# A change to a kernel

A Trainium2 kernel in raw Bass. Each change is traced through the code before it is run; then its result is given, and at the end why.

## The inputs

From the reference program:

~~~python
D_MODEL = 2048
BATCH = 1
SEQ = 256
DEPTH = 1
DEC_BATCH = 8
DEC_SEQ = 4
PAST_LEN = 2048
PAGE_SIZE = 128
N_HEADS = 16
N_KV_HEADS = 4
HEAD_DIM = 64
Q_GROUP = N_HEADS // N_KV_HEADS
ATTN_WIDTH = N_HEADS * HEAD_DIM
KV_WIDTH = N_KV_HEADS * HEAD_DIM
WINDOW = 128
ATTN_BLOCK = 128
ROPE_THETA = 10000.0
POOL_WINDOWS = (2, 4, 8, 16)
N_POOL_GROUPS = 4
POOL_WIDTH = D_MODEL // 2
POOL_GROUP = POOL_WIDTH // N_POOL_GROUPS
POOL_OUT_GROUP = D_MODEL // N_POOL_GROUPS
POOL_HIST = max(POOL_WINDOWS) - 1
IN_WIDTH = ATTN_WIDTH + 2 * KV_WIDTH + POOL_WIDTH + 2 * D_MODEL
PEER_HEADS = 8
N_KEYS = 128
N_EXPERTS = N_KEYS * N_KEYS
D_KEY = 256
HALF_KEY = D_KEY // 2
PEER_TOPK = 16
PEER_CHUNK = 128
ALPHA = (2.0 * DEPTH) ** 0.25
BETA = (8.0 * DEPTH) ** -0.25
LN_EPS = 1e-5
NEG_INF = -1e30
kernel_name = 'hybrid_pool_swa_peer_decode_step'
_drawn_inputs = setup_inputs
def setup_inputs(seed: int = 0) -> dict:
    key = jax.random.key(seed)
    ks = jax.random.split(key, 24)
    f32 = jnp.float32
    buf = min(WINDOW, PAST_LEN)
    nrm = lambda k, shape, scale: jax.random.normal(k, shape, f32) * scale
    return {
        'x_prompt': nrm(ks[0], (BATCH, SEQ, D_MODEL), 1.0),
        'x_sample': nrm(ks[1], (DEC_BATCH, DEC_SEQ, D_MODEL), 1.0),
        'cache_k': nrm(ks[2], (DEC_BATCH, buf, N_KV_HEADS, HEAD_DIM), 1.0),
        'cache_v': nrm(ks[3], (DEC_BATCH, buf, N_KV_HEADS, HEAD_DIM), 1.0),
        'state_pool': nrm(ks[4], (DEC_BATCH, POOL_HIST, POOL_WIDTH), 1.0),
        'w_in': nrm(ks[5], (D_MODEL, IN_WIDTH), D_MODEL ** -0.5),
        'b_in': nrm(ks[6], (IN_WIDTH,), 0.02),
        'attn_sinks': nrm(ks[7], (N_HEADS,), 0.5),
        'w_attn_br': nrm(ks[8], (ATTN_WIDTH, D_MODEL), ATTN_WIDTH ** -0.5),
        'w_pool': nrm(ks[9], (N_POOL_GROUPS, POOL_GROUP, POOL_OUT_GROUP), POOL_GROUP ** -0.5),
        'pool_scale': 1.0 + nrm(ks[10], (N_POOL_GROUPS, POOL_OUT_GROUP), 0.1),
        'w_out': nrm(ks[11], (D_MODEL, D_MODEL), BETA * D_MODEL ** -0.5),
        'ln1_g': 1.0 + nrm(ks[12], (D_MODEL,), 0.02),
        'ln1_b': nrm(ks[13], (D_MODEL,), 0.02),
        'w_query': nrm(ks[14], (D_MODEL, PEER_HEADS * D_KEY), D_MODEL ** -0.5),
        'sub_keys': nrm(ks[15], (PEER_HEADS, 2, N_KEYS, HALF_KEY), HALF_KEY ** -0.5),
        'peer_u': nrm(ks[16], (N_EXPERTS, D_MODEL), D_MODEL ** -0.5),
        'peer_v': nrm(ks[17], (N_EXPERTS, D_MODEL), BETA),
        'ln2_g': 1.0 + nrm(ks[18], (D_MODEL,), 0.02),
        'ln2_b': nrm(ks[19], (D_MODEL,), 0.02),
    }
def setup_inputs(seed=0):
    import zlib
    import numpy as np
    out = dict(_drawn_inputs(seed))
    spreads = {}
    factors = {'b_in': 2.763, 'attn_sinks': 8.0, 'ln2_g': 2.841, 'ln2_b': 2.912}
    for name, (base, spread) in spreads.items():
        noise = np.random.default_rng([zlib.crc32(name.encode()), seed]).standard_normal(out[name].shape)
        drawn = base * np.exp(spread * noise) if base else spread * noise
        out[name] = __import__('jax').numpy.asarray(drawn.astype(out[name].dtype))
    for name, factor in factors.items():
        out[name] = (out[name] * factor).astype(out[name].dtype)
    return out
~~~

## The kernel

This version passes the check below. Parts that the changes do not touch are left out, as marked.

~~~python
from contextlib import ExitStack
import numpy as np
import concourse.bass as bass
from concourse import mybir
F32 = mybir.dt.float32
F32R = mybir.dt.float32r
U32 = mybir.dt.uint32
ALU = mybir.AluOpType
ACT = mybir.ActivationFunctionType
AX_X = mybir.AxisListType.X
P = 128
D = 2048
# ... lines 13 to 15 left out
T = SEQ + NS
# ... lines 17 to 25 left out
ALPHA = 2.0 ** 0.25
EPS = 1e-5
NEG = -1e30
SCALE = HD ** -0.5
KT = D // P
HU = KT * P // 2
CH = 3
NHALF = 2 * PH
PHASES = {"u": (8, 1), "kv": (4, 1), "q": (8, 1), "gates": (32, 1), "pool": (2, 8), "attn": (8, 2),
          "out": (16, 1), "query": (16, 1), "peer_u": (128, 1), "peer_v": (128, 2)}
UNIT0, OUT0 = {}, {}
_u = _o = 0
for _name, (_n, _k) in PHASES.items():
    UNIT0[_name], OUT0[_name] = _u, _o
    _u += _n
    _o += _n * _k
UNITS = _u
ACT_EV0 = {"u": 0, "kv": 8, "q": 12, "gates": 20, "query": 52, "peer_u": 68}
# ... lines 44 to 51 stand in the diff
TG = TOKS * 8
ROT = (0, 1, 3, 4)
KEY_BANK = (2, 5)
TW = T + 8
CONST = {}
_c = 0
for _name, _n in (("ident", 128), ("cos", T), ("sin", T), ("mask", 2 * WIN), ("smask", WIN + NS),
                  ("ratio", PG * 16), ("iota", 128)):
    CONST[_name] = (_c, _c + _n)
    _c += _n
CONSTS = _c
VEC = {}
_c = 0
for _name, _n in (("b_in", 52), ("scale", 16), ("sink", 16), ("ssink", 4), ("g1", 16), ("b1", 16),
                  ("g2", 16), ("b2", 16)):
    VEC[_name] = (_c, _c + _n)
    _c += _n
VECS = _c
def const_table():
# ... lines 71 to 73 left out
    put("ident", np.eye(P))
# ... lines 75 to 105 left out
def layer(nc, xT, w_in, w_pool, w_attn, w_out, w_query, keysT, peer_u, peer_v, vecs, consts,
# ... lines 107 to 109 left out
    with ctx:
        def sb(name, shape, dt=F32):
            return ctx.enter_context(nc.sbuf_tensor(name, shape, dt))
        def sem(name):
            return ctx.enter_context(nc.semaphore(name))
# ... lines 115 to 124 left out
        ones = sb("ones", [P, P])
# ... lines 126 to 148 left out
        GG, o_front = carve(0, 32, T)
# ... lines 150 to 157 left out
        SIN = GG[:, 20:24, :].rearrange("p a t -> p (a t)").rearrange("p (a n) -> p a n", a=8)
        UOUT = GG[:, 30, 0:8 * NS]
        HOUT = GG[:, 31, 0:8 * HIST]
# ... lines 161 to 179 left out
        SQ = GG[:, 26:28, :]
        SUMF, SQF, FIRST, VAR, RS0, MEAN = (GG[:, n, :] for n in (22, 23, 24, 25, 28, 31))
# ... lines 182 to 190 left out
        LV, o = carve(o, CH, TOPK)
        LI, o = carve(o, CH, TOPK)
        X1, o = carve(o, CH, PH, TOPK)
        X2, o = carve(o, CH, PH, TOPK)
        GA, o = carve(o, CH, PH, TOPK)
        I1, o = carve(o, CH, PH, TOPK)
        I2, o = carve(o, CH, PH, TOPK)
        CS1, o = carve(o, CH, PH, 1)
        AB, o_ab = carve(o_st, 2, 8, T)
        GB, o_ab = carve(o_ab, 2, WITH, 8 * TG)
        assert o_ab == head
        I1T, o_ab = carve(max(o, o_ab + 6 * TOKS * P), T)
        I2T, o_ab = carve(o_ab, T)
        GS, o_ab = carve(o_ab, TOKS, P)
        ps = ctx.enter_context(nc.psum_tensor("ps", [P, 8, 512], F32))
        SB4 = ps[:, 2:6, :]
        TB = ps[:, 6, :]
        OB = ps[:, 7, :]
# ... lines 209 to 214 stand in the diff
            return cst[:, CONST[name][0]:CONST[name][1]]
        def V(name):
            return vec[:, VEC[name][0]:VEC[name][1]]
        loaded = [sem(f"half_loaded_{n}") for n in range(4)]
        hi_ready, lo_ready = sem("hi_ready"), sem("lo_ready")
        outs_done = sem("outs_done")
        ev_act, ev_dve = sem("evicted_by_act"), sem("evicted_by_dve")
        x_loaded = [sem(f"x_loaded_{n}") for n in range(4)]
        vec_in = sem("vec_in")
        x_hi, x_lo = sem("x_hi_ready"), sem("x_lo_ready")
        consts_in, caches_in, state_in, keys_in, x_again = (
            sem(n) for n in ("consts_in", "caches_in", "state_in", "keys_in", "x_again"))
        d_split, k_rope, q_rope = sem("pooled_split"), sem("k_rotated"), sem("q_rotated")
        q_side = sem("sample_q_side_by_side")
        dve = sem("dve_order")
        v_turned, v_copied = sem("v_turned"), sem("v_copied")
        sc_cache, sc_copied, sc_turned = sem("s_cache_scores"), sem("s_scores_copied"), sem("s_scores_turned")
        s_sm, s_exp, s_prob = sem("s_shifted"), sem("s_exp"), sem("s_probs")
# ... lines 233 to 238 left out
        ln_pe, ln_dve, n_aff, n_hi, n_lo = (sem(n) for n in (
            "ln_pe", "ln_dve", "ln_scaled", "h_hi", "h_lo"))
        n_full, y_affine = sem("h_ready"), sem("y_affine_by_dve")
        ln_mean, ln_pcentred = sem("ln_mean"), sem("ln_centred_by_pool")
        ln_centred, ln_var, ln_sqrt, y_normed = (sem(n) for n in (
            "ln_centred", "ln_variance", "ln_sqrt", "y_normed"))
# ... lines 245 to 258 left out
        def bc(ap, axis, n):
            a = ap.unsqueeze(axis)
            shape = list(a.shape)
            shape[axis] = n
            return a.broadcast_to(shape)
# ... lines 264 to 275 left out
        def gate_bank(j, t):
            return ps[:, 2 + 2 * (j % 2) + t // 2, 256 * (t % 2):256 * (t % 2) + 256].rearrange(
# ... lines 278 to 285 left out
        def norm_first(ve, own, link, n, done, take):
            def centre(e):
                ve.wait_ge(ev_dve, done + e + 1)
                ve.scalar_tensor_tensor(out=R[:, e, :], in0=TB[:, 0:T], scalar=-float(KT // 2), in1=R[:, e, :],
                                        op0=ALU.mult, op1=ALU.add).then_inc(shifted, 1)
            def add_sum(e):
# ... lines 292 to 296 left out
                if e < KT - 1:
                    marks["sum"] = own.inc(ve.tensor_tensor(SUM, SUM, R[:, e, :], ALU.add))
                else:
                    ve.tensor_tensor(SUMF, SUM, R[:, e, :], ALU.add).then_inc(ln_dve, 1)
            def add_square(e):
# ... lines 302 to 306 left out
                if e < KT - 1:
                    ve.tensor_tensor(SUMSQ, SUMSQ, SQ[:, e % 2], ALU.add).then_inc(sq_added, 1)
                else:
                    ve.tensor_tensor(SQF, SUMSQ, SQ[:, e % 2], ALU.add).then_inc(ln_dve, 1)
            def low(e):
                if n == 0:
                    ve.wait_ge(gr_hi, e + 1)
                    ve.scalar_tensor_tensor(out=bl[:, e, 0:T], in0=R[:, e, :], scalar=V("g1")[:, e:e + 1],
                                            in1=bh[:, e, 0:T].bitcast(F32), op0=ALU.mult, op1=ALU.subtract)\
                        .then_inc(gr_lo, 1)
            def finish(e):
                add_sum(e)
                add_square(e)
            marks = {}
            for e in range(2):
                take(e)
            ve.wait_ge(ev_dve, done + 2)
            ve.tensor_tensor(FIRST, R[:, 0, :], R[:, 1, :], ALU.add).then_inc(ln_dve, 1)
            for e in range(2, 4):
                take(e)
            ve.wait_ge(ln_pe, 3 * n + 1)
# ... lines 328 to 340 stand in the diff
            act.wait_ge(shifted, KT * n + e + 1)
            if e >= 2:
                act.wait_ge(sq_added, (KT - 1) * n + e - 1)
# ... lines 344 to 372 stand in the diff
                else:
                    ve.wait_ge(ln_centred, own_tiles.index(e) + 1)
                ve.tensor_tensor(R[:, e, :], R[:, e, :], RSTD, ALU.mult).then_inc(n_aff, 1)
                if e - 2 >= AFFINE:
                    affine(e - 2)
            for e in range(KT - 2, KT):
                affine(e)
        def norm_pool(pool):
            pool.wait_ge(ln_mean, 2)
# ... lines 382 to 389 stand in the diff
            pe.matmul(TB[:, 0:T], ones[:, :], FIRST, start=True, stop=True).then_inc(ln_pe, 1)
        def norm_sums(pe, n):
# ... lines 392 to 397 stand in the diff
                out = HO[c][r, P * (g // 2):P * (g // 2) + P]
                for kb, pr in enumerate(probs):
                    last = pe.matmul(out, VN[:, kb, g * HD:g * HD + HD], pr[:, g, :],
                                     start=(kb == 0), stop=(kb == len(probs) - 1))
            return last
        @block.sync
        def _(sp):
            def load(src, u0, i, j):
                for h in range(2):
                    sp.wait_ge(lo_ready, 2 * (u0 + j) + h - 3 + i * 4)
                    sp.dma_start(raw[:, j % 2, h * HU:h * HU + HU], src[:, h * HU:h * HU + HU])\
                        .then_inc(loaded[2 * (j % 2) + h], 16)
            def stream(src, u0, n, first=0):
                with sp.Fori(0, n // 2) as i:
                    for j in range(2):
                        load(src[first + 2 * i + j], u0, i, j)
            for n in range(4):
                sp.dma_start(R[:, 4 * n:4 * n + 4, :], xT[:, 4 * n:4 * n + 4, :]).then_inc(x_loaded[n], 16)
# ... lines 416 to 456 left out
            for e in range(0, KT, 2):
                if e < AFFINE:
                    sp.wait_ge(y_normed, e + 2)
                else:
                    sp.wait_ge(y_affine, e + 2 - AFFINE)
# ... lines 462 to 464 left out
        def _(pool):
            def lower_half(j, h, mark):
                pool.wait_ge(hi_ready, mark)
                s = slice(h * HU, h * HU + HU)
                pool.tensor_tensor(wl[:, j, s], raw[:, j, s], wh[:, j, s].bitcast(F32),
                                   ALU.subtract).then_inc(lo_ready, 1)
# ... lines 471 to 473 left out
            for n, (h, j) in enumerate(((0, 0), (0, 1), (1, 0), (1, 1))):
# ... lines 475 to 480 left out
        def _(act):
            def hi(phase, i, j):
# ... lines 483 to 485 left out
                for h in range(2):
                    act.wait_ge(loaded[2 * k + h], 16 * (UNIT0[phase] // 2 + (j + 1) // 2 + 1) + i * 8)
                    s = slice(h * HU, h * HU + HU)
                    act.activation(wh[:, k, s], raw[:, k, s], ACT.Copy).then_inc(hi_ready, 1)
# ... lines 490 to 499 left out
            for n in range(4):
                act.wait_ge(x_loaded[n], 16)
                act.activation(ah[:, 4 * n:4 * n + 4, :], R[:, 4 * n:4 * n + 4, :], ACT.Copy).then_inc(x_hi, 1)
                if n in (0, 1):
                    for j in range(2):
                        act.wait_ge(loaded[2 * j + n], 16)
                        s = slice(n * HU, n * HU + HU)
                        act.activation(wh[:, j, s], raw[:, j, s], ACT.Copy).then_inc(hi_ready, 1)
            act.wait_ge(vec_in, 16)
            act.activation(bh[:, :, T:T + 1], V("g1").unsqueeze(2), ACT.Copy).then_inc(gb_hi, 1)
            act.activation(bh[:, :, T + 1:T + 2], V("b1").unsqueeze(2), ACT.Copy).then_inc(gb_hi, 1)
            def ev_u(i, j):
                wait_out("u", i + j)
                bias = V("b_in")[:, bass.ds(i + j, 1)]
                act.activation(UP[:, bass.ds(i + j, 1), 16:16 + SEQ], ps[:, j:j + 1, 0:SEQ], ACT.Identity, bias=bias)
                act.activation(US[:, bass.ds(i + j, 1), :, 16:20].rearrange("p a b s -> p (a b) s"),
                               ps[:, j, SEQ:T].rearrange("p (b s) -> p b s", b=DB),
# ... lines 517 to 522 left out
            act.activation(HOUT.rearrange("p (a s) -> p a s", a=8), UP[:, :, 16 + SEQ - HIST:], ACT.Copy)\
                .then_inc(u_rows, 1)
            act.activation(UOUT.rearrange("p (a s) -> p a s", a=8 * DB),
                           US[:, :, :, 16:20].rearrange("p a b s -> p (a b) s"), ACT.Copy).then_inc(u_rows, 1)
            act.wait_ge(x_lo, 4)
            def ev_kv(i, j):
                wait_out("kv", i + j)
                act.activation(R[:, bass.ds(8 + i + j, 1), :], ps[:, j:j + 1, 0:T], ACT.Identity,
                               bias=V("b_in")[:, bass.ds(8 + i + j, 1)]).then_inc(ev_act, 1)
            def ev_q(i, j):
                wait_out("q", i + j)
                act.activation(R[:, bass.ds(i + j, 1), :], ps[:, j:j + 1, 0:T], ACT.Identity,
                               bias=V("b_in")[:, bass.ds(12 + i + j, 1)]).then_inc(ev_act, 1)
            def ev_gate(i, j):
                wait_out("gates", i + j)
                act.activation(GG[:, bass.ds(i + j, 1), :], ps[:, j % 2:j % 2 + 1, 0:T], ACT.Sigmoid,
# ... lines 539 to 548 left out
            for j in range(SAMPLE_UNITS):
                if j == 0:
                    act.wait_ge(v_turned, 1)
                    act.wait_ge(d_split, PG)
                    act.activation(VN, TB.rearrange("p (a b) -> p a b", a=2), ACT.Copy).then_inc(v_copied, 1)
                    act.activation(VS[0:NS, :], OB[0:NS, 0:KW], ACT.Copy).then_inc(v_copied, 1)
                if j == 3:
                    act.wait_ge(sc_cache, 1)
                    act.activation(CS, ps[:, 2, :].rearrange("p (a b) -> p a b", a=4), ACT.Copy)\
# ... lines 558 to 562 left out
                if j == 6:
                    act.wait_ge(s_pt, 1)
                    act.activation(CS, TB.rearrange("p (a b) -> p a b", a=4), ACT.Copy).then_inc(s_ptc, 1)
                    act.activation(SM[0:NS, 0:2, :].rearrange("p a b -> p (a b)"),
                                   ps[0:NS, 2, :], ACT.Copy).then_inc(s_ptc, 1)
                hi("gates", 0, j)
                if j == 7:
                    act.wait_ge(s_pv, 1)
                    for odd in range(2):
                        act.activation(own_rows(bh, odd), own_cols(odd), ACT.Copy).then_inc(s_oh, 1)
                ev_gate(0, j)
            def attn_out(m, c):
                act.wait_ge(h_pv, 2 * m + c + 1)
                act.activation(o_tiles(bh, m, c), HO[c].rearrange("p (a b) -> p a b", a=2), ACT.Copy)\
                    .then_inc(h_oh, 1)
            with act.Fori(0, QG) as m:
                first = SAMPLE_UNITS + HEAD_UNITS * m
                for j in range(HEAD_UNITS):
# ... lines 581 to 584 left out
                            act.activation(buf[:, :, 0:n], buf[:, :, 0:n], ACT.Exp).then_inc(h_exp, 1)
                            act.activation(SX[:, 1, 4 * c:4 * c + 4], SX[:, 1, 4 * c:4 * c + 4],
                                           ACT.Exp).then_inc(h_exp, 1)
                    if j in (3, 4, 5):
                        n = j - 3
                        act.wait_ge(h_pt, 3 * m + n + 1)
                        dst = (CS, PS[:, 0], PS[:, 1])[n]
                        act.activation(dst, TB.rearrange("p (a b) -> p a b", a=4), ACT.Copy).then_inc(h_ptc, 1)
                    hi("gates", first, j)
                    if j == 5:
                        attn_out(m, 0)
                    ev_gate(first, j)
                attn_out(m, 1)
            act.dma_start(k_shift, k_nat[:, DS:, :]).then_inc(stored, 16)
            act.dma_start(v_shift, vc[DS:, :, :]).then_inc(stored, 16)
            act.dma_start(st_shift, st_nat[:, DS:, :]).then_inc(stored, 16)
            for j in range(2):
                hi("pool", 0, j)
# ... lines 603 to 614 stand in the diff
                               bias=gb[:, l % 2, 1:2]).then_inc(ev_act, 1)
                g, b = V("g1")[:, l:l + 1], V("b1")[:, l:l + 1]
                act.wait_ge(n_aff, l + 1)
                act.activation(ah[:, l, :], R[:, l, :], ACT.Identity, scale=g, bias=b).then_inc(n_hi, 1)
                act.wait_ge(n_hi, l + 1)
                act.activation(R[:, l, :], R[:, l, :], ACT.Identity, scale=g, bias=b).then_inc(n_full, 1)
            for l in range(1, NHALF):
                hi("query", l - l % 2, l % 2)
                ev_query(l - 1)
            ev_query(NHALF - 1)
            def ev_peer(i, j):
                wait_out("peer_u", 8 * i + j)
                if j % 4 == 0:
                    act.wait_ge(a_stored[j // 4], 16 * i + 1)
                act.activation(ST[:, j // 4, j % 4, :], ps[:, j % 2, 0:T], ACT.Gelu).then_inc(ev_act, 1)
            def store_half(i, half):
                act.wait_ge(ev_act, ACT_EV0["peer_u"] + 8 * i + 4 * half + 4)
                act.dma_start(a_dram[2 * i + half], ST[:, half, :, :].rearrange("p e t -> p (e t)"))\
# ... lines 633 to 646 left out
                        store_half(i, 0)
                    ev_peer(i, j)
                store_half(i, 1)
            act.wait_ge(sc_ev, NHALF + 2)
            with act.Fori(0, BEFORE - 1) as i:
                peer_block(i)
            act.wait_ge(r_exp_in, 1)
            act.activation(CV, CV, ACT.Exp).then_inc(r_exp, 1)
            with act.Fori(BEFORE - 1, BEFORE + 1) as i:
                peer_block(i)
            with act.Fori(1, WITH) as i:
                peer_block(BEFORE + i, i - 1)
            peer_block(BEFORE + WITH, WITH - 1)
            with act.Fori(BEFORE + WITH + 1, BLOCKS) as i:
                peer_block(i)
            with act.Fori(0, 60) as i:
                for j in range(2):
                    hi("peer_v", 2 * i, j)
# ... lines 665 to 675 stand in the diff
                               bias=V("b2")[:, e:e + 1]).then_inc(y_normed, 1)
        @block.vector
        def _(ve):
            own = Tally(dve)
            def link(instruction):
                ve.wait_ge(dve, own.inc(instruction))
            for s in (h_prob, h_ol, g_ev):
                ve.sem_inc(s, 1)
            ve.memset(tiny[:, :], 0.0)
            ve.memset(ones[:, :], 1.0 / D).then_inc(ones_set, 1)
            ve.wait_ge(ones_set, 1)
            for n in range(4):
                ve.wait_ge(x_hi, n + 1)
                s = slice(4 * n, 4 * n + 4)
                ve.tensor_tensor(al[:, s, :], R[:, s, :], ah[:, s, :].bitcast(F32), ALU.subtract).then_inc(x_lo, 1)
            for n, name in enumerate(("g1", "b1")):
                ve.wait_ge(gb_hi, n + 1)
                ve.tensor_tensor(bl[:, :, T + n:T + n + 1], V(name).unsqueeze(2),
                                 bh[:, :, T + n:T + n + 1].bitcast(F32), ALU.subtract).then_inc(gb_lo, 1)
# ... lines 695 to 702 left out
            for g in range(PG):
                t = slice(2 * g, 2 * g + 2)
                src = (UP[:, t], US[:, t])
                for level in range(g + 1):
# ... lines 707 to 709 left out
                    ve.tensor_tensor(dst[0][:, :, lo:], src[0][:, :, lo:], src[0][:, :, lo - step:-step], ALU.add)
                    link(ve.tensor_tensor(dst[1][:, :, :, lo:], src[1][:, :, :, lo:],
                                          src[1][:, :, :, lo - step:-step], ALU.add))
                    src = dst
                link(ve.tensor_tensor(src[0][:, :, 16:32], src[0][:, :, 16:32], bc(ratio[:, g, :], 1, 2), ALU.mult))
                w = 1.0 / (2 << g)
                ve.scalar_tensor_tensor(out=PD[:, :, 0:SEQ], in0=src[0][:, :, 16:], scalar=w,
                                        in1=UP[:, t, 16:], op0=ALU.mult, op1=ALU.subtract)
                for k in range(2):
                    last = ve.scalar_tensor_tensor(
                        out=PD[:, k, SEQ:T].rearrange("p (b s) -> p b s", b=DB), in0=src[1][:, k, :, 16:],
                        scalar=w, in1=US[:, 2 * g + k, :, 16:], op0=ALU.mult, op1=ALU.subtract)
                link(last)
                link(ve.tensor_copy(bh[:, t, 0:T], PD))
                ve.tensor_tensor(bl[:, t, 0:T], PD, bh[:, t, 0:T].bitcast(F32), ALU.subtract).then_inc(d_split, 1)
                ve.wait_ge(d_split, g + 1)
            angles = ps[:, 4, 0:T], ps[:, 5, 0:T]
            for bank, name in zip(angles, ("cos", "sin")):
                link(ve.tensor_copy(bank, C(name)))
            def rope(a, b, t0, t1, n, done):
                cos, sin = (bc(t, 1, n) for t in angles)
                ve.tensor_tensor(t0, b, sin, ALU.mult)
                link(ve.tensor_tensor(t1, a, sin, ALU.mult))
                ve.tensor_tensor(a, a, cos, ALU.mult)
                link(ve.tensor_tensor(b, b, cos, ALU.mult))
                ve.tensor_tensor(a, a, t0, ALU.subtract)
                last = ve.tensor_tensor(b, b, t1, ALU.add)
# ... lines 737 to 745 left out
            def softmax(buf, n, sink, x, shifted):
                link(ve.tensor_reduce(SX[:, 0, x], buf[:, :, 0:n], AX_X, ALU.max))
                link(ve.tensor_tensor(SX[:, 0, x], SX[:, 0, x], sink, ALU.max))
                ve.tensor_tensor(SX[:, 1, x], sink, SX[:, 0, x], ALU.subtract).then_inc(shifted, 1)
                ve.tensor_tensor(buf[:, :, 0:n], buf[:, :, 0:n], bc(SX[:, 0, x], 2, n), ALU.subtract)\
                    .then_inc(shifted, 1)
            def divide(buf, n, x, exped, value, done):
                ve.wait_ge(exped, value)
                link(ve.tensor_reduce(SX[:, 2, x], buf[:, :, 0:n], AX_X, ALU.add))
                link(ve.tensor_tensor(SX[:, 2, x], SX[:, 2, x], SX[:, 1, x], ALU.add))
                link(ve.reciprocal(SX[:, 3, x], SX[:, 2, x]))
                ve.tensor_tensor(buf[:, :, 0:n], buf[:, :, 0:n], bc(SX[:, 3, x], 2, n), ALU.mult)\
# ... lines 758 to 780 left out
            ve.scalar_tensor_tensor(out=SM[:, :, 0:WIN], in0=TB.rearrange("p (a b) -> p a b", a=4), scalar=SCALE,
                                    in1=bc(mask[:, 0:WIN], 1, 4), op0=ALU.mult, op1=ALU.add)
            link(ve.scalar_tensor_tensor(out=SM[:, :, WIN:WIN + NS], in0=SB4[:, :, 256:256 + NS], scalar=SCALE,
                                         in1=bc(mask[:, WIN:], 1, 4), op0=ALU.mult, op1=ALU.add))
# ... lines 785 to 787 left out
            for odd in range(2):
                ve.tensor_tensor(own_rows(bl, odd), own_cols(odd), own_rows(bh, odd).bitcast(F32), ALU.subtract)\
                    .then_inc(s_ol, 1)
            join_halves(QS, lambda r, half: R[r, half:half + 1, :]).then_inc(h_q, 1)
            with ve.Fori(0, QG) as m:
                own.start(m, 2 * 6)
                sink = V("sink")[:, bass.ds(4 * m, 4)]
                for c, n in ((0, WIN), (1, 2 * WIN)):
# ... lines 796 to 798 left out
                    link(ve.scalar_tensor_tensor(
                        out=buf[:, :, 0:n], in0=SB4[:, :, 0:WIN] if c == 0 else SB4[:, :, WIN:3 * WIN],
                        scalar=SCALE, in1=bc(C("mask")[:, 2 * WIN - n:], 1, 4), op0=ALU.mult, op1=ALU.add))
# ... lines 802 to 805 left out
                for c in range(2):
                    ve.wait_ge(h_oh, 2 * m + c + 1)
                    ve.tensor_tensor(o_tiles(bl, m, c), HO[c].rearrange("p (a b) -> p a b", a=2),
                                     o_tiles(bh, m, c).bitcast(F32), ALU.subtract).then_inc(h_ol, 1)
                own.stop(QG)
            for o in range(16):
                ve.wait_ge(outs_done, OUT0["pool"] + o + 2)
                ve.scalar_tensor_tensor(out=GG[:, o, :], in0=ps[:, ROT[o % 4], 0:T], scalar=V("scale")[:, o:o + 1],
                                        in1=GG[:, o, :], op0=ALU.mult, op1=ALU.mult).then_inc(ev_dve, 1)
            ve.wait_ge(ev_dve, 16)
            with ve.Fori(0, 4) as i:
                own.start(i, 4 * 3)
                for j in range(4):
                    o = 4 * i + j
                    ve.wait_ge(outs_done, OUT0["attn"] + o + 2)
                    m = ps[:, ROT[j]:ROT[j] + 1, 0:T]
                    link(ve.tensor_tensor(m, m, GG[:, bass.ds(16 + o, 1), :], ALU.mult))
                    link(ve.tensor_tensor(m, m, GG[:, bass.ds(o, 1), :], ALU.add))
                    link(ve.tensor_copy(ah[:, bass.ds(o, 1), :], m))
                    ve.tensor_tensor(al[:, bass.ds(o, 1), :], m, ah[:, bass.ds(o, 1), :].bitcast(F32),
                                     ALU.subtract).then_inc(ev_dve, 1)
                own.stop(4)
            ve.wait_ge(x_again, 16)
            def take_out(e):
                ve.wait_ge(outs_done, OUT0["out"] + e + 2)
                ve.scalar_tensor_tensor(out=R[:, e, :], in0=R[:, e, :], scalar=ALPHA, in1=ps[:, e % 2, 0:T],
# ... lines 832 to 838 stand in the diff
            def key_scores_copy(l):
                ve.wait_ge(r_pe, l + 1)
                ve.tensor_copy(SC[:, 0:2, l, :], ps[:, KEY_BANK[l % 2], 0:256].rearrange("p (c n) -> p c n", c=2))
                ve.tensor_copy(SC[0:NS, 2, l, :], ps[0:NS, KEY_BANK[l % 2], 256:384]).then_inc(sc_ev, 1)
            def ev_query(l):
                a = ps[:, ROT[l % 4], :]
                ve.wait_ge(outs_done, OUT0["query"] + l + 2)
                if l >= 2:
                    ve.wait_ge(ev_act, ACT_EV0["query"] + l - 1)
                link(ve.tensor_copy(gb[:, l % 2, :], a[:, T:T + 2]))
                link(ve.scalar_tensor_tensor(out=QT[:, l % 2, :], in0=MEAN, scalar=gb[:, l % 2, 0:1],
                                             in1=a[:, 0:T], op0=ALU.mult, op1=ALU.subtract))
                ve.tensor_tensor(QT[:, l % 2, :], QT[:, l % 2, :], RSTD, ALU.mult).then_inc(q_normed, 1)
            def h_tile(e):
                link(ve.tensor_tensor(R[:, e, :], R[:, e, :], LNP[0], ALU.subtract))
                ve.tensor_tensor(R[:, e, :], R[:, e, :], RSTD, ALU.mult).then_inc(n_aff, 1)
            def h_low(e):
                ve.wait_ge(n_full, e + 2)
                ve.tensor_tensor(al[:, e:e + 2, :], R[:, e:e + 2, :], ah[:, e:e + 2, :].bitcast(F32),
                                 ALU.subtract).then_inc(n_lo, 1)
# ... lines 859 to 869 left out
            ve.tensor_scalar(R[:, :, :], R[:, :, :], ALPHA, None, ALU.mult).then_inc(y_init, 1)
# ... lines 871 to 895 left out
            with ve.Fori(0, PH) as h:
                own.start(h, CH + 15)
                for c in range(CH):
                    a = TV[:, c, bass.ds(2 * h, 1), :].rearrange("p a n -> p (a n)")
                    b = TV[:, c, bass.ds(2 * h + 1, 1), :].rearrange("p a n -> p (a n)")
                    mark = own.inc(ve.tensor_tensor(LS[:, c, :].rearrange("p (a b) -> p a b", a=16),
                                                    bc(a, 2, 16), bc(b, 1, 16), ALU.add))
# ... lines 903 to 912 left out
            ve.tensor_tensor(flat(CV), flat(CV), flat(CS1).broadcast_to([P, CH * PH, TOPK]), ALU.subtract)\
# ... lines 914 to 922 left out
            for c in range(CH):
                for half, (x, out) in enumerate(((X1, I1), (X2, I2))):
                    e4 = picked.rearrange("p (h k) j -> p h k j", h=PH)
                    ks = bc(bc(iota16, 1, PH), 2, TOPK)
                    link(ve.tensor_tensor(e4, bc(x[:, c], 3, 16), ks, ALU.is_equal))
                    names = TI[:, c].rearrange("p (h s) j -> p s h j", s=2)[:, half]
                    link(ve.tensor_tensor(e4, e4, bc(names, 2, TOPK), ALU.mult))
                    link(ve.tensor_reduce(out[:, c].rearrange("p h k -> p (h k)"), picked, AX_X, ALU.add))
            ve.wait_ge(r_exp, 1)
            link(ve.tensor_reduce(flat(CS1).rearrange("p a b -> p (a b)"), flat(CV), AX_X, ALU.add))
            link(ve.reciprocal(CS1, CS1))
            ve.tensor_tensor(flat(GA), flat(CV), flat(CS1).broadcast_to([P, CH * PH, TOPK]), ALU.mult)\
                .then_inc(r_idx, 1)
            for n, dst in enumerate((I1T, I2T, gT[:, :])):
                ve.wait_ge(r_pe, NHALF + n + 1)
                link(ve.tensor_copy(dst, ps[:, 4 + n, 0:T]))
            link(ve.tensor_copy(gh[:, :], gT[:, :]))
            link(ve.tensor_tensor(gl[:, :], gT[:, :], gh[:, :].bitcast(F32), ALU.subtract))
            e1, marks = ps[:, 6, :].rearrange("p (t e) -> p t e", t=TOKS), {}
            iotas = ps[:, 7, :].rearrange("p (t e) -> p t e", t=TOKS)
            link(ve.tensor_copy(iotas, bc(C("iota"), 1, TOKS)))
# ... lines 944 to 949 left out
            def one_hots(i, j):
                ve.tensor_tensor(OH[:, j % 2, 0], iotas, spread(I2T, i, j), ALU.is_equal)
                ve.wait_ge(dve, marks["e1"])
                for half, g in enumerate((gh, gl)):
                    last = ve.tensor_tensor(OH[:, j % 2, 1 + half], e1, spread(g, i, j).bitcast(F32), ALU.mult)
                last.then_inc(oh_ready, 1)
            def gate_step(i, j, ahead):
                n = 8 * i + j
                ve.wait_ge(r_pe, NHALF + 3 + n + 1)
                both = ps[:, 2 + 2 * (j % 2):4 + 2 * (j % 2), :].rearrange("p b (t s e) -> p (b t) s e", t=2, s=2)
# ... lines 960 to 967 left out
                ve.tensor_tensor(to[:, :, :, TOKS * j:TOKS * j + TOKS].rearrange("p a e t -> p t (a e)"),
                                 both[:, :, 0, :], GS, ALU.add).then_inc(g_ev, 1)
# ... lines 970 to 981 left out
            def gate(s, e):
                a = AB[:, s, e, :].rearrange("p (w t) -> p w t", w=WITH)
                g = GB[:, s].rearrange("p w (e t) -> p w e t", e=8)[:, :, e, :]
                link(ve.tensor_tensor(a, a, g, ALU.mult))
                link(ve.tensor_copy(bh[:, 8 * s + e, 0:T], AB[:, s, e, :]))
                ve.tensor_tensor(bl[:, 8 * s + e, 0:T], AB[:, s, e, :], bh[:, 8 * s + e, 0:T].bitcast(F32),
                                 ALU.subtract).then_inc(act_ready, 1)
            def take(o, j, i):
                ve.wait_ge(outs_done, OUT0["peer_v"] + i + o + 2)
                ve.tensor_tensor(R[:, j, :], R[:, j, :], ps[:, ROT[o % 4], 0:T], ALU.add).then_inc(ev_dve, 1)
# ... lines 992 to 994 left out
                gate(0, e)
            ve.wait_ge(y_init, 1)
            def v_block(i, s):
                ve.wait_ge(blk_in[1 - s], 64 * (i + s + 1))
                ve.wait_ge(outs_done, OUT0["peer_v"] + 32 * i + 16 * s + 1)
                gate(1 - s, 0)
                for u in range(8):
                    if u < 7:
                        gate(1 - s, u + 1)
                    for j in range(2):
                        take(16 * s + 2 * u + j, 2 * u + j, 32 * i)
            with ve.Fori(0, BLOCKS // 2 - 1) as i:
                own.start(i, 32)
                for s in range(2):
                    v_block(i, s)
                own.stop(BLOCKS // 2 - 1)
            v_block(BLOCKS // 2 - 1, 0)
            def take_last(e):
# ... lines 1013 to 1021 stand in the diff
                out = ps[:, bank, 0:cols]
                for n, (t, k) in enumerate(tiles):
                    w = wh[:, slot, t * P:t * P + P]
                    if t % 8 == 0:
                        pe.wait_ge(hi_ready, 2 * u + t // 8 + 1)
                    if m_wait:
                        pe.wait_ge(m_wait[0], m_wait[1] + n + 1)
                    pe.matmul(out, w, mh(k), start=(n == 0), stop=False)
                    pe.matmul(out, w, ml(k), start=False, stop=False)
                for n, (t, k) in enumerate(tiles):
                    if t % 8 == 0:
                        pe.wait_ge(lo_ready, 2 * u + t // 8 + 1)
                    last = pe.matmul(out, wl[:, slot, t * P:t * P + P], mh(k), start=False,
                                     stop=(n == len(tiles) - 1))
                last.then_inc(outs_done, 1)
            def a_op(t):
                return lambda k: t[:, k, 0:T]
            FULL = [(k, k) for k in range(KT)]
# ... lines 1040 to 1049 left out
            def together(mh, ml, come, groups):
                passes = ((wh, mh), (wh, ml), (wl, mh))
                def step(j, k, n):
# ... lines 1053 to 1057 left out
                    last = pe.matmul(ps[:, j, 0:T], w[:, j, k * P:k * P + P], m[:, k, :],
# ... lines 1059 to 1080 left out
            for c in range(2):
                for v in range(2):
                    pe.transpose(TB[:, (2 * c + v) * P:(2 * c + v + 1) * P], V2[:, v, c * P:c * P + P], ident)
            for v in range(2):
                last = pe.transpose(OB[0:NS, v * P:v * P + P], V2[:, v, SEQ:T], ident)
            last.then_inc(v_turned, 1)
            for j in range(SAMPLE_UNITS):
                if j == 3:
                    pe.wait_ge(q_side, 1)
                    pe.wait_ge(caches_in, 32)
                    for b in range(DB):
                        out = ps[:, 2, :].rearrange("p (n b i) -> p n b i", n=HEADS, b=DB)[:, :, b, :]
# ... lines 1093 to 1096 left out
                if j == 4:
                    pe.wait_ge(sc_copied, 1)
                    pe.wait_ge(v_copied, 2)
                    for g in range(KVH):
                        pe.transpose(TB[:, g * P:g * P + P], CS[:, g, :], ident)
# ... lines 1102 to 1107 left out
                if j == 6:
                    pe.wait_ge(s_prob, 1)
                    for g in range(KVH):
                        pe.transpose(TB[:, g * P:g * P + P], SM[:, g, 0:WIN], ident)
                    for g in range(KVH):
                        last = pe.transpose(ps[0:NS, 2, g * P:g * P + P], SM[:, g, WIN:WIN + NS], ident)
# ... lines 1114 to 1129 left out
            with pe.Fori(0, QG) as m:
                first = SAMPLE_UNITS + HEAD_UNITS * m
                for j in range(HEAD_UNITS):
# ... lines 1133 to 1142 left out
                    if j in (3, 4, 5):
# ... lines 1144 to 1148 left out
                        for g in range(KVH):
                            last = pe.transpose(TB[:, g * P:g * P + P], src[:, g, kb * P:kb * P + P], ident)
# ... lines 1151 to 1189 left out
            def first_queries(j, ks):
                u = UNIT0["query"] + j
                for n, (w, m) in enumerate(((wh, bh), (wh, bl), (wl, bh))):
                    for k in ks:
# ... lines 1194 to 1197 left out
                        last = pe.matmul(ps[:, ROT[j], 0:T + 2], w[:, j, k * P:k * P + P], m[:, k, 0:T + 2],
# ... lines 1199 to 1205 left out
            def key_scores(l, j):
# ... lines 1207 to 1210 left out
                for c, n in ((0, P), (1, P), (2, NS)):
                    last = pe.matmul(ps[0:n, b:b + 1, c * P:c * P + P], QT[:, j, c * P:c * P + n], rhs,
# ... lines 1213 to 1216 left out
            for j in range(2):
                pe.wait_ge(ev_dve, DVE_EV0["out"] + KT - 1 + j)
                first_queries(j, early)
                if j == 0:
                    norm_sums(pe, 0)
# ... lines 1222 to 1240 left out
            for j in range(8):
                if j == 7:
                    pe.wait_ge(r_idx, NHALF + PH + 1)
                    for src, dst in ((I1, ps[:, 4, :]), (I2, ps[:, 5, :]), (GA, ps[:, 6, :])):
                        for c, n in ((0, P), (1, P), (2, NS)):
                            last = pe.transpose(dst[:, c * P:c * P + n],
                                                src[0:n, c].rearrange("p h k -> p (h k)"), ident[0:n, 0:n])
# ... lines 1248 to 1262 left out
            with pe.Fori(BEFORE + WITH, BLOCKS) as i:
                for j in range(8):
                    u_unit(8 * i, j)
            pe.wait_ge(ev_act, ACT_EV0["peer_u"] + 128)
            pe.wait_ge(act_ready, 8)
            def v_unit(i, s, j):
                pairs("peer_v", 16 * i + 8 * s, j,
                      lambda k: bh[:, 8 * s + k, 0:T], lambda k: bl[:, 8 * s + k, 0:T])
            with pe.Fori(0, BLOCKS // 2 - 1) as i:
                for s in range(2):
                    pe.wait_ge(act_ready, 16 * i + 8 * s + 8)
                    for j in range(8):
                        v_unit(i, s, j)
            pe.wait_ge(act_ready, 8 * BLOCKS - 8)
            with pe.Fori(0, 4) as n:
                for j in range(2):
                    pairs("peer_v", 112 + 2 * n, j, a_op(bh), a_op(bl))
            pe.wait_ge(act_ready, 8 * BLOCKS)
            for j in range(8):
# ... lines 1282 to 1288 stand in the diff
           w_pool, pool_scale, w_out, ln1_g, ln1_b, w_query, sub_keys, peer_u, peer_v, ln2_g, ln2_b):
    import concourse.bacc as bacc
    from concourse.bass_utils import run_bass_kernel_spmd
    r = np.arange(32)
    halves = [np.concatenate([h * HD + 32 * s + r for h in hs])
              for hs in [[QG * g + m for g in range(KVH)] for m in range(QG)] for s in range(2)]
    keys = [AW + np.concatenate([g * HD + 32 * s + r for g in range(KVH)]) for s in range(2)]
    cols = np.concatenate([np.arange(AW + 2 * KW, AW + 2 * KW + PW), *keys, np.arange(AW + KW, AW + 2 * KW),
                           *halves, np.arange(AW + 2 * KW + PW, w_in.shape[1])])
    rows = np.concatenate([(QG * (2 * gh + gl) + m) * HD + np.arange(HD)
                           for gh in range(2) for m in range(QG) for gl in range(2)])
    x = np.concatenate([np.asarray(x_prompt).reshape(SEQ, D), np.asarray(x_sample).reshape(NS, D)])
    (cache_k, cache_v, state_pool, w_in, b_in, attn_sinks, w_attn_br, w_pool, pool_scale, w_out, ln1_g, ln1_b,
     w_query, sub_keys, peer_u, peer_v, ln2_g, ln2_b) = (np.asarray(a) for a in (
         cache_k, cache_v, state_pool, w_in, b_in, attn_sinks, w_attn_br, w_pool, pool_scale, w_out, ln1_g,
         ln1_b, w_query, sub_keys, peer_u, peer_v, ln2_g, ln2_b))
    unit = KT * P
    st = np.zeros((P, 8, 16 + DB * 16), np.float32)
# ... lines 1307 to 1310 left out
        np.repeat(attn_sinks.reshape(KVH, QG).T, NS, axis=0),
        ln1_g.reshape(KT, P).T, ln1_b.reshape(KT, P).T, ln2_g.reshape(KT, P).T, ln2_b.reshape(KT, P).T], axis=1)
# ... lines 1313 to 1349 left out
~~~

## The check

Each version is built for the chip and then run in the instruction-level simulator with its race detector on. The run must end, and the outputs must be finite and agree with the reference within bounds. A version can fail by a data race, a semaphore race, a deadlock, NaN or inf, wrong values, a read of memory that it has not written, or a refusal by the build. The simulator fills memory that was never written with NaN and refuses most reads of bytes that still belong to an earlier tile.

## Change 1, to the kernel above

~~~diff
--- before.py
+++ after.py
@@ -44,8 +44,9 @@
 DVE_EV0 = {"pool": 0, "attn": 16, "out": 32, "peer_v": 48}
 SAMPLE_UNITS = 8
 HEAD_UNITS = (32 - SAMPLE_UNITS) // QG
-POOL_PAIRS = range(1, 8)
-AFFINE = 12
+POOL_PAIRS = range(2, 8)
+AFFINE = 14
+TOK3 = T // 3
 BLOCKS = 16
 BEFORE, WITH = 5, 9
 TOKS = T // (WITH * 8)
@@ -209,6 +210,9 @@
         SUM, SUMSQ = ps[:, 2, 0:T], ps[:, 5, 0:T]
         LNP = (OB[:, 0:T], ps[:, 2, 0:T])
         TMP, RSTD = ps[:, 5, 0:T], TB[:, 0:T]
+        STAT = ps[0:TOK3, 3, 0:3], ps[0:TOK3, 4, 0:3]
+        S3 = GG[0:TOK3, 29, 128:158].rearrange("p (n c) -> p n c", c=3)
+        ONE, DIAG = GG[0:TOK3, 29, 0:P], GG[0:TOK3, 30, :].rearrange("p (c t) -> p c t", c=3)
         HO = (OB[:, 0:256], OB[:, 256:512])
         ident = cst[:, CONST["ident"][0]:CONST["ident"][1]]
         def C(name):
@@ -328,13 +332,15 @@
             for e in range(4):
                 centre(e)
             for e in range(4, KT):
+                if e > 6:
+                    finish(e - 1)
                 take(e)
                 centre(e)
-                for f in {4: (0, 1), 5: (2, 3)}.get(e, (e - 2,)):
+                for f in {4: (0, 1), 5: (2, 3), 6: (4, 5)}.get(e, ()):
                     finish(f)
+                for f in {4: (0, 1), 5: (2, 3), 6: (4, 5)}.get(e, (e - 1,) if e < KT - 1 else ()):
                     low(f)
-            for e in range(KT - 2, KT):
-                finish(e)
+            finish(KT - 1)
             for e in range(KT - 2, KT):
                 low(e)
         def norm_tile(act, n, e):
@@ -344,29 +350,46 @@
             act.activation(SQ[:, e % 2], R[:, e, :], ACT.Square).then_inc(squared, 1)
             if n == 0:
                 act.activation(bh[:, e, 0:T], R[:, e, :], ACT.Copy, scale=V("g1")[:, e:e + 1]).then_inc(gr_hi, 1)
-        def norm_stats(ve, link, n):
-            ve.wait_ge(ln_pe, 3 * n + 2)
+        def norm_stats(ve, link):
+            ve.wait_ge(ln_pe, 2)
             ve.tensor_copy(MEAN, LNP[0]).then_inc(ln_mean, 1)
-            ve.wait_ge(ln_mean, n + 1)
+            ve.wait_ge(ln_mean, 1)
             link(ve.tensor_tensor(VAR, LNP[0], MEAN, ALU.mult))
-            ve.wait_ge(ln_pe, 3 * n + 3)
+            ve.wait_ge(ln_pe, 3)
             ve.scalar_tensor_tensor(out=TMP, in0=LNP[1], scalar=EPS, in1=VAR, op0=ALU.add, op1=ALU.subtract)\
                 .then_inc(ln_var, 1)
-            ve.wait_ge(ln_sqrt, n + 1)
+            ve.wait_ge(ln_sqrt, 1)
             link(ve.reciprocal(RSTD, VAR))
             link(ve.tensor_copy(RS0, RSTD))
             link(ve.tensor_tensor(VAR, RSTD, RS0, ALU.mult))
             link(ve.scalar_tensor_tensor(out=VAR, in0=TMP, scalar=-0.5, in1=VAR, op0=ALU.mult, op1=ALU.mult))
             link(ve.scalar_tensor_tensor(out=RSTD, in0=VAR, scalar=1.5, in1=RSTD, op0=ALU.add, op1=ALU.mult))
-        def norm_last(ve):
+        def norm_last(ve, link):
             by_pool = [2 * p + j for p in POOL_PAIRS for j in range(2)]
             own_tiles = [e for e in range(KT) if e not in by_pool]
             def affine(e):
                 ve.wait_ge(n_aff, KT + e + 1)
                 ve.tensor_scalar(R[:, e, :], R[:, e, :], V("g2")[:, e:e + 1], V("b2")[:, e:e + 1],
                                  ALU.mult, ALU.add).then_inc(y_affine, 1)
-            for e in own_tiles:
+            def centre(e):
                 ve.tensor_tensor(R[:, e, :], R[:, e, :], LNP[0], ALU.subtract).then_inc(ln_centred, 1)
+            mean, var, dev, rs, w = (S3[:, n] for n in (0, 1, 2, 3, 4))
+            ve.wait_ge(ln_pe, 3 + 2)
+            link(ve.tensor_copy(mean, STAT[0]))
+            link(ve.tensor_tensor(w, mean, mean, ALU.mult))
+            ve.wait_ge(ln_pe, 3 + 3)
+            ve.scalar_tensor_tensor(out=var, in0=STAT[1], scalar=EPS, in1=w, op0=ALU.add, op1=ALU.subtract)\
+                .then_inc(ln_var, 1)
+            centre(own_tiles[0])
+            ve.wait_ge(ln_sqrt, 2)
+            link(ve.reciprocal(rs, dev))
+            link(ve.tensor_tensor(w, rs, rs, ALU.mult))
+            link(ve.scalar_tensor_tensor(out=w, in0=w, scalar=-0.5, in1=var, op0=ALU.mult, op1=ALU.mult))
+            link(ve.scalar_tensor_tensor(out=rs, in0=w, scalar=1.5, in1=rs, op0=ALU.add, op1=ALU.mult))
+            ve.tensor_tensor(DIAG, bc(ident[0:TOK3, 0:TOK3], 1, 3), bc(rs, 2, TOK3), ALU.mult).then_inc(ln_dve, 1)
+            for e in own_tiles[1:]:
+                centre(e)
+            ve.wait_ge(ln_pe, 3 + 4)
             for e in range(KT):
                 if e in by_pool:
                     ve.wait_ge(ln_pcentred, by_pool.index(e) // 2 + 1)
@@ -382,8 +405,8 @@
             for p in POOL_PAIRS:
                 r = R[:, 2 * p:2 * p + 2, :]
                 pool.tensor_tensor(r, r, bc(MEAN, 1, 2), ALU.subtract).then_inc(ln_pcentred, 1)
-        def norm_act(act, n):
-            act.wait_ge(ln_var, n + 1)
+        def norm_act(act):
+            act.wait_ge(ln_var, 1)
             act.activation(VAR, TMP, ACT.Sqrt).then_inc(ln_sqrt, 1)
         def norm_c(pe, n):
             pe.wait_ge(ln_dve, 3 * n + 1)
@@ -392,6 +415,17 @@
             for k, total in enumerate((SUMF, SQF)):
                 pe.wait_ge(ln_dve, 3 * n + 2 + k)
                 pe.matmul(LNP[k], ones[:, :], total, start=True, stop=True).then_inc(ln_pe, 1)
+        def last_sums(pe):
+            for k, total in enumerate((SUMF, SQF)):
+                pe.wait_ge(ln_dve, 3 + 2 + k)
+                if k == 0:
+                    pe.matmul(LNP[0], ones[:, :], total, start=True, stop=True)
+                for c in range(3):
+                    last = pe.matmul(STAT[k][:, c:c + 1], total[:, c * TOK3:c * TOK3 + TOK3],
+                                     ones[:, 0:1], start=True, stop=True)
+                last.then_inc(ln_pe, 1)
+            pe.wait_ge(ln_dve, 3 + 4)
+            pe.matmul(RSTD, ONE, DIAG.rearrange("p c t -> p (c t)"), start=True, stop=True).then_inc(ln_pe, 1)
         def values(pe, c, probs):
             for g in range(KVH):
                 r = slice(64 * (g % 2), 64 * (g % 2) + 64)
@@ -603,12 +637,11 @@
             units("attn", 8, 0, lambda i, j: None)
             for l in range(KT):
                 hi("out", l - l % 2, l % 2)
-                for e in {4: (0, 1), 5: (2, 3)}.get(l, (l - 2,) if l > 5 else ()):
+                for e in {4: (0, 1), 5: (2, 3), 6: (4, 5)}.get(l, (l - 1,) if l > 6 else ()):
                     norm_tile(act, 0, e)
-            norm_tile(act, 0, KT - 2)
             hi("query", 0, 0)
             norm_tile(act, 0, KT - 1)
-            norm_act(act, 0)
+            norm_act(act)
             def ev_query(l):
                 act.wait_ge(q_normed, l + 1)
                 act.activation(QT[:, l % 2, :], QT[:, l % 2, :], ACT.Identity, scale=-1.0,
@@ -665,11 +698,13 @@
             for u in range(8):
                 if u < 7:
                     hi("peer_v", 120 + u - u % 2, u % 2)
-                for e in range(max(2 * u - 4, 0), max(2 * u - 2, 0)):
+                for e in {2: range(5)}.get(u, (2 * u - 1, 2 * u) if u > 2 else ()):
                     norm_tile(act, 1, e)
-            for e in range(KT - 4, KT):
-                norm_tile(act, 1, e)
-            norm_act(act, 1)
+            norm_tile(act, 1, KT - 1)
+            act.wait_ge(ln_pe, 3 + 2)
+            act.activation(MEAN, LNP[0], ACT.Copy).then_inc(ln_mean, 1)
+            act.wait_ge(ln_var, 2)
+            act.activation(S3[:, 2], S3[:, 1], ACT.Sqrt).then_inc(ln_sqrt, 1)
             for e in range(AFFINE):
                 act.wait_ge(n_aff, KT + e + 1)
                 act.activation(R[:, e, :], R[:, e, :], ACT.Identity, scale=V("g2")[:, e:e + 1],
@@ -832,7 +867,7 @@
                                         op0=ALU.mult, op1=ALU.add).then_inc(ev_dve, 1)
             ve.wait_ge(ev_dve, DVE_EV0["attn"] + KT)
             norm_first(ve, own, link, 0, DVE_EV0["out"], take_out)
-            norm_stats(ve, link, 0)
+            norm_stats(ve, link)
             ve.sem_inc(sc_ev, 1)
             ve.memset(SC[:, 2], 0.0).then_inc(sc_ev, 1)
             ve.wait_ge(sc_ev, 2)
@@ -1013,9 +1048,9 @@
                 ve.wait_ge(outs_done, OUT0["peer_v"] + 16 * (BLOCKS - 1) + e + 2)
                 ve.tensor_tensor(R[:, e, :], R[:, e, :], ps[:, ROT[e % 4], 0:T], ALU.add).then_inc(ev_dve, 1)
             ve.wait_ge(act_ready, 8 * BLOCKS)
+            link(ve.memset(ONE, 1.0))
             norm_first(ve, own, link, 1, DVE_EV0["peer_v"] + 16 * (BLOCKS - 1), take_last)
-            norm_stats(ve, link, 1)
-            norm_last(ve)
+            norm_last(ve, link)
         @block.tensor
         def _(pe):
             def product(bank, slot, tiles, mh, ml, u, m_wait=None, cols=T):
@@ -1282,7 +1317,7 @@
                 v_unit(BLOCKS // 2 - 1, 1, j)
                 if j == 1:
                     norm_c(pe, 1)
-            norm_sums(pe, 1)
+            last_sums(pe)
 def _axes(a, shape, order):
     return np.ascontiguousarray(a.reshape(shape).transpose(order))
 def kernel(x_prompt, x_sample, cache_k, cache_v, state_pool, w_in, b_in, attn_sinks, w_attn_br,
~~~

### Trace

1. Hunks in order.
- Constants: `POOL_PAIRS` 2..7, `AFFINE` 14, `TOK3` = 288/3 = 96.
- Names: `STAT` (96 partitions, banks 3 and 4, columns 0:3), `S3` and `ONE` (GG tile 29), `DIAG` (GG tile 30).
- `norm_first`: new order of `finish` and `low`.
- `norm_stats`: norm 0 only. `norm_last`: token-major statistics, one early `centre`.
- `norm_act`: norm 0 only. `last_sums`: new PE sequence.
- ACT "out" loop and last-block loop: `norm_tile` moved. ACT now writes `MEAN` and the square root in `S3`.
- Vector: `memset(ONE)`, new calls. PE: `last_sums`.

2. `norm_first` coverage.
- e=4: finish and low 0,1. e=5: 2,3. e=6: 4,5.
- e=7: finish(6), take(7), centre(7), low(6).
- A middle trip, e=10: finish(9), take, centre, low(9).
- e=15: finish(14), take, centre, no low. The tail is finish(15), low(14), low(15).
- Every tile 0..15 appears once in each list, in order.

3. ACT coverage.
- Norm 0: l=4 (0,1), l=5 (2,3), l=6 (4,5), l=7..15 gives l-1 = 6..14, then 15.
- Norm 1: u=2 gives 0..4, u=3 gives 5,6, u=4 gives 7,8, u=7 gives 13,14, then 15.
- Both are complete.

4. Can norm 0 deadlock, now that finish(e-1) precedes take(e)? In `hi`, the count `(j+1)//2+1` converts one unit ahead, so step l converts unit l+1. The wait guarding slot reuse is left out; taken as completion of unit l-1, it needs take(l-3).
- Vector e=7 blocks in finish(6) until ACT l=7 finishes hi and tile 6. That needs take(4), centre(6) and, by `sq_added`, finish(4), all earlier on Vector.
- At e=15, finish(14) needs tile 14 at l=15, hence take(12) and centre(14). No cycle.

5. Can norm 1 deadlock? At u=2 ACT converts local unit 3, then tiles 0..4.
- Tile 4 needs centre(4), whose output 4 comes from local unit 2, converted at u=1. It also needs `sq_added` for tile 2, which is finish(2) at Vector e=5, after take(5) from the same unit 2.
- finish(5) at e=6 needs tile 5 at u=3, after the conversion of unit 4 (slot free once unit 2 is done).
- finish(8) at e=9 needs tile 8 at u=4 and centre(8) at e=8.
- finish(14) needs tile 14 at u=7; unit 7 was already converted at u=6. The order is feasible throughout.

6. Semaphore counts.
- `ln_dve`: norm 0 gives 3. Norm 1: FIRST 4, SUMF 5, SQF 6, DIAG 7. PE waits 5, 6, 7.
- `ln_pe`: norm 0 gives 3. `norm_c` 4, sums 5, squares 6, broadcast 7. Vector waits 5, 6, 7 and ACT waits 5.
- `ln_mean`: Vector 1, ACT 2. The Pool wait for 2 can only be met after both, and the Vector wait for 1 precedes ACT's increment through `ln_pe`.
- `ln_var` and `ln_sqrt` reach 2. Each has a producer before its waiter.

7. Banks 3 and 4. take(14) reads `ROT[2]` = 3 and take(15) reads `ROT[3]` = 4. `centre` waits on `ev_dve`, SUMF follows on Vector, and PE waits `ln_dve` 5 before writing STAT. Squares go to bank 4 while Vector reads bank 3, so those differ. TB (bank 6) is rewritten after `ln_dve` 7, past all first-stage centres.

8. Three STAT matmuls in one bank each use `start=True`. By the Trainium skill's PSUM page, `first_mm` clears bits but not data, and nothing accumulates across columns. All 96×3 cells read were written.

9. Values.
- STAT[t,c] = Σp total[p,96c+t]/2048, the mean of token 96c+t.
- var = E[x²] + EPS − mean², and `dev` is its square root.
- The correction is rs·(1.5 − 0.5·var·rs²).
- DIAG[k,c,t] = δ(k,t)·rs[k,c]. The contraction with `ONE` over 96 rows puts rs[t,c] at column 96c+t in every partition, which is RSTD.
- `ONE` is 1.0, not 1/D, as needed.

10. Operands. The stationary slice is [128,96], the moving one [128,1], the output [96,1]. The last product is [96,128] by [96,288] into 288 columns, within a bank. `STAT[1]` is the only PSUM input of its Vector instruction. `S3` takes columns 128:158, clear of `ONE`. GG tiles 22 to 28 and 31 hold the other norm temporaries; 29 and 30 collide with none printed.

11. Are tiles 29 and 30 still someone's data? `memset(ONE)` comes after `act_ready` 8*BLOCKS, when all gating of AB and GB is done, and it is linked. DIAG is written later still. `ident` sits in `cst`; the loads into `cst` are not printed, so nothing is claimed about them.

12. `S3` order: `mean` and `w` are linked; `var` signals ACT; `dev` is read after `ln_sqrt` 2; each later step is linked; DIAG signals PE, and its inputs are complete.

13. Pool may now start when ACT has copied MEAN. ACT got `ln_pe` 5, so all centres and sums are finished. Its Square of tile 15 precedes the copy in ACT's strict FIFO, so Pool's write of R[15] follows that read. SQF does not read R.

14. Bank 7: ACT reads `LNP[0]` for MEAN after `ln_pe` 5. Vector's `centre(own_tiles[0])` also reads it, before `ln_sqrt` 2, so nothing orders the two. Bytes are only read, so there is no value hazard in the ordinary sense. On silicon the Trainium skill's PSUM page counts reads against reads in one bank and quadrant as a collision that can return wrong data. Vector first does two small linked operations, waits `ln_pe` 6, and does a third, but ACT's 288-column copy may still be running. Centres 1..3 come after `ln_sqrt` 2, past the copy. Whether the simulator's detector reports two reads is not stated. This stays open as the main risk.

15. Tail: Pool owns tiles 4..15, Vector 0..3. `ln_centred` reaches 4 and `ln_pcentred` 6. ACT scales 0..13, Vector 14 and 15. Sync waits `y_normed` 14 at e=12 and `y_affine` 2 at e=14. All are reachable.

16. Forecast: counts, loop order, addresses and algebra agree, and no write is unordered against another access. The riskiest new access is ACT's MEAN read of bank 7 beside Vector's first centre. `act.wait_ge(ln_pe, 3 + 2)` closes it against PE's write; only the read pair is left. A pass is expected, with a bank conflict as the main alternative.

Verdict before the run: it passes the check (chance of passing: 72 in 100).

### Result

The version failed with a data race.

~~~text
PsumBankConflict: PSUM bank conflict (core 0): DVE READ(ps) and the earlier Activation READ(ps) both use PSUM bank 7, partitions 0-31, and nothing orders them: the earlier instruction is Activation instruction #1115 and engine DVE is only synchronized with Activation instructions through #1114.
Prior Instruction I-2502 : ACT Activation wait:S[ln_pe]>=5 out=[dt.float32@F_set+8928:[[15975, 128], [1, 288]]] in=[dt.float32@ps_set+3584:[[4096, 128], [1, 288]], 0, 1, 0] func=ActivationFunctionType.Copy  update:S[ln_mean]++1
Current Instruction I-4816 : DVE TensorTensor out=[dt.float32@R_set:[[4608, 128], [1, 288]]] in=[dt.float32@R_set:[[4608, 128], [1, 288]], dt.float32@ps_set+3584:[[4096, 128], [1, 288]]] op=AluOpType.subtract  update:S[ln_centred]++1
~~~

## Trying a fix

Step 14 found this pair: ACT's `act.activation(MEAN, LNP[0], ACT.Copy)`, I-2502, against Vector's first `centre(own_tiles[0])`, I-4816, both reading bank 7. The repair makes Vector wait for `ln_mean` 2 before that centre; the later centres follow `ln_sqrt` 2.

~~~diff
--- before.py
+++ after.py
@@ -381,4 +381,5 @@
             ve.scalar_tensor_tensor(out=var, in0=STAT[1], scalar=EPS, in1=w, op0=ALU.add, op1=ALU.subtract)\
                 .then_inc(ln_var, 1)
+            ve.wait_ge(ln_mean, 2)
             centre(own_tiles[0])
             ve.wait_ge(ln_sqrt, 2)
~~~

ACT's copy increments `ln_mean` to 2 on completion, so Vector's first bank 7 read now follows it. The copy needs only `ln_pe` 5, and Vector has already issued the `ln_var` increment, so no cycle forms. The count 2 needs Vector's own earlier increment and ACT's, as in Pool's wait. The residual risk is a fault hidden behind this one, in the Pool centring, the `DIAG` product or the tail, where the code after I-4816 has not yet been shown to run. Chance of passing: 88 in 100.

The patched version passed the check.

The run confirms that `ve.wait_ge(ln_mean, 2)` orders Vector's first centre after ACT's copy of `LNP[0]`, and that nothing behind it fails the check; the patched version was not run on a chip. This is a cure: the wait adds the missing edge and keeps the token-major statistics. It gives up only the possible overlap of that centre with the copy.

## Why change 1 failed

The rule comes from the Trainium skill's PSUM page: two different engines on one bank and 32-partition quadrant must be ordered, reads against reads included. Before the change `norm_stats` made the MEAN copy on Vector itself, so both reads sat on one engine.

A chip would be exposed too: by that page colliding reads raise `PSUM_COLLISION` and mostly return wrong data. Whether the two reads overlap in time here was not run.

The trace in hindsight. Step 14 found the exact pair and then let it go. It wrote "so nothing orders the two" and, near its close, "Whether the simulator's detector reports two reads is not stated."

The check fails a version for a data race, and the page that step 14 cites counts reads against reads as a collision. The unordered pair was therefore strong ground to forecast a failure, although the printed check does not say how the detector treats two reads; the run showed that it reports them. Step 14's phrase "no value hazard in the ordinary sense" also sits badly with that page's wrong data for colliding readers.

Step 16 named a bank conflict as the main alternative, but rested its forecast of a pass on writes: "no write is unordered against another access". That test is too narrow for PSUM. `act.wait_ge(ln_pe, 3 + 2)` orders the copy after PE's writes and, through `ln_dve` 5, after Vector's work up to `SUMF`, but it does not hold back Vector's later centre. The remark that centres 1 to 3 come after `ln_sqrt` 2 holds, since ACT runs the copy before the square root. The `ln_mean` counts of step 6 hold as well, and the patched version's wait for 2 rests on them.

To carry over. When a change moves a PSUM read to another engine, list every other engine's reads of that bank as well as its writes, and require that semaphores order each pair that shares a 32-partition quadrant, directly or through other engines. Two engines' reads in one bank and quadrant collide too when they run at the same time.
